# A change to a kernel

A Trainium2 kernel in Tile. Each change is traced through the code before it is run; then its result is given, and at the end why.

## The inputs

From the reference program:

~~~python
D_MODEL = 1024
BATCH = 1
SEQ = 512
DEPTH = 2
HEAD_DIM = 64
FOX_HEADS = 8
NSA_HEADS = 8
NSA_KV_HEADS = 2
NSA_GROUP = NSA_HEADS // NSA_KV_HEADS
CMP_BLOCK = 32
CMP_STRIDE = 16
CMP_HIDDEN = 4 * HEAD_DIM
SEL_BLOCK = 64
SEL_TOPK = 16
WINDOW = 512
Q_BLOCK = 128
ROPE_THETA = 500000.0
ROPE_DIM = HEAD_DIM // 4
D_FF = 4 * D_MODEL
RMS_EPS = 1e-6
FORGET_BIAS_INIT = 3.0
FORCE_SCORE = 1e6
NEG_BIG = -1e30
FOX_W = FOX_HEADS * HEAD_DIM
NSA_W = NSA_HEADS * HEAD_DIM
KV_W = NSA_KV_HEADS * HEAD_DIM
SPLITS = (FOX_W, FOX_W, FOX_W, FOX_HEADS, NSA_W, 6 * KV_W, 3 * NSA_HEADS, D_MODEL, D_MODEL)
D_IN = sum(SPLITS)
kernel_name = 'hybrid_fox_nsa_block'
_drawn_inputs = setup_inputs
def setup_inputs(seed: int = 0) -> dict:
    key = jax.random.key(seed)
    ks = jax.random.split(key, 17)
    f32 = jnp.float32
    nrm = lambda k, shape, fan_in: jax.random.normal(k, shape, f32) * fan_in ** -0.5
    return {
        'x': jax.random.normal(ks[0], (BATCH, SEQ, D_MODEL), f32),
        'norm_mix': 1.0 + 0.02 * jax.random.normal(ks[1], (DEPTH, D_MODEL), f32),
        'w_in': nrm(ks[2], (DEPTH, D_MODEL, D_IN), D_MODEL),
        'b_forget': FORGET_BIAS_INIT + 0.1 * jax.random.normal(ks[3], (DEPTH, FOX_HEADS), f32),
        'cmp_pos': 0.02 * jax.random.normal(ks[4], (DEPTH, 2, CMP_BLOCK, HEAD_DIM), f32),
        'cmp_w1': nrm(ks[5], (DEPTH, 2, CMP_BLOCK * HEAD_DIM, CMP_HIDDEN), CMP_BLOCK * HEAD_DIM),
        'cmp_b1': 0.02 * jax.random.normal(ks[6], (DEPTH, 2, CMP_HIDDEN), f32),
        'cmp_w2': nrm(ks[7], (DEPTH, 2, CMP_HIDDEN, HEAD_DIM), CMP_HIDDEN),
        'cmp_b2': 0.02 * jax.random.normal(ks[8], (DEPTH, 2, HEAD_DIM), f32),
        'w_o_fox': nrm(ks[9], (DEPTH, FOX_W, D_MODEL), FOX_W),
        'w_o_nsa': nrm(ks[10], (DEPTH, NSA_W, D_MODEL), NSA_W),
        'w_out': nrm(ks[11], (DEPTH, D_MODEL, D_MODEL), D_MODEL),
        'norm_mlp': 1.0 + 0.02 * jax.random.normal(ks[12], (DEPTH, D_MODEL), f32),
        'w_up': nrm(ks[13], (DEPTH, D_MODEL, D_FF), D_MODEL),
        'w_down': 0.5 * nrm(ks[14], (DEPTH, D_FF, D_MODEL), D_FF),
        'norm_final': 1.0 + 0.02 * jax.random.normal(ks[15], (D_MODEL,), f32),
    }
def setup_inputs(seed=0):
    import zlib
    import numpy as np
    out = dict(_drawn_inputs(seed))
    spreads = {}
    factors = {'norm_mix': 6.233,
     'b_forget': 3.511,
     'cmp_pos': 8.0,
     'cmp_b1': 8.0,
     'cmp_b2': 7.141,
     'norm_mlp': 3.565,
     'norm_final': 2.855}
    for name, (base, spread) in spreads.items():
        noise = np.random.default_rng([zlib.crc32(name.encode()), seed]).standard_normal(out[name].shape)
        drawn = base * np.exp(spread * noise) if base else spread * noise
        out[name] = __import__('jax').numpy.asarray(drawn.astype(out[name].dtype))
    for name, factor in factors.items():
        out[name] = (out[name] * factor).astype(out[name].dtype)
    return out
~~~

## The kernel

This version passes the check below. Parts that the changes do not touch are left out, as marked.

~~~python
from collections import deque
from contextlib import ExitStack
import numpy as np
import concourse.bacc as bacc
import concourse.bass as bass
import concourse.tile as tile
from concourse import mybir
from concourse.bass_utils import run_bass_kernel_spmd
F32 = mybir.dt.float32
F32R = mybir.dt.float32r
AF = mybir.ActivationFunctionType
OP = mybir.AluOpType
AX = mybir.AxisListType
L = 2
D = 1024
T = 512
KT = D // 128
NB = T // 128
# ... lines 19 to 44 left out
def constants():
# ... lines 46 to 55 left out
    t["cmask"] = np.where(ok, 0.0, NEG).astype(np.float32).reshape(128, 128)
    t["rowv"] = (q >= 31).astype(np.float32)
    cc, cs = rope_tables(np.arange(32) * 16 + 31)
    t["ccmp"] = np.concatenate([cc, cc], axis=1)
    t["scmp"] = np.concatenate([cs, cs], axis=1)
    return t
def col_blocks(w):
    k, m = w.shape
    return np.ascontiguousarray(w.reshape(k // 128, 128, m // 128, 128).transpose(2, 1, 0, 3))
def row_chunks(w):
    return np.ascontiguousarray(w.reshape(4, 2, 128, w.shape[1]).transpose(0, 2, 1, 3))
# ... lines 67 to 73 stand in the diff
        for p in range(4):
            order += [C_KA + 128 * p, C_QA + 128 * p]
        order += [C_KC, C_VC, C_KS, C_KW] + [C_QB + 128 * p for p in range(4)]
        order += [C_GA + 128 * m for m in range(8)] + [C_GB + 128 * m for m in range(8)]
        cols = np.concatenate([np.arange(c, c + 128) for c in order])
        wb.append(col_blocks(w[:, cols]))
        wva.append(row_chunks(w[:, C_VA:C_VA + 512]))
        g2 = np.concatenate([w[:, C_VS:C_VS + 128], w[:, C_VW:C_VW + 128],
                             w[:, C_F:C_F + 8], w[:, C_G:C_G + 24]], axis=1)
        wg2.append(row_chunks(g2))
        both = []
        for name in ("w_o_fox", "w_o_nsa"):
            b = col_blocks(a[name][l])
            both.append(b.reshape(4, 2, 128, 4 * 128).transpose(0, 2, 1, 3))
# ... lines 88 to 96 stand in the diff
        s["b2k"] = np.tile(a["cmp_b2"][l, 0], 2)[:, None]
        for n, i in (("pos_k", 0), ("pos_v", 1)):
            s[n] = a["cmp_pos"][l, i].reshape(16, 2, 64).transpose(1, 2, 0).reshape(128, 16)
        k2 = a["cmp_w2"][l, 0].reshape(2, 128, 64).transpose(1, 0, 2)
        s["w2k"] = np.concatenate([k2, k2], axis=2).reshape(128, 256)
        s["w2v"] = a["cmp_w2"][l, 1].reshape(2, 128, 64).transpose(1, 0, 2).reshape(128, 128)
        s["bf"] = np.broadcast_to(a["b_forget"][l], (128, 8))
        s["b2v"] = np.broadcast_to(a["cmp_b2"][l, 1], (128, 64))
# ... lines 105 to 112 stand in the diff
    d["gain"] = np.ascontiguousarray(np.stack(gains).reshape(5 * 8, 128).T, dtype=np.float32)
    cq, sq = rope_tables(np.arange(T))
    d["rope"] = np.ascontiguousarray(np.stack([cq, sq], axis=1))
    return d
def run(*gens):
    for g in gens:
        for _ in g:
            pass
class Body:
    def __init__(self, ctx, tc, nc, a):
        self.tc, self.nc, self.a = tc, nc, a
        P = lambda name, bufs, **kw: ctx.enter_context(tc.tile_pool(name=name, bufs=bufs, **kw))
        self.cp = P("cp", 1)
        self.sb = P("sb", 1)
# ... lines 127 to 139 stand in the diff
            self.nc.sync.dma_start(raw[:, :n], src)
            self.loaded.append((raw, src, n))
    def convert(self):
        nc = self.nc
        if not self.loaded:
            self.fetch()
        if not self.loaded:
            return
        raw, src, n = self.loaded.popleft()
        if self.spots:
            h, lo = self.spots.popleft()
        else:
            h = self.t("wh", [128, 1024], F32R)
            lo = self.t("wl", [128, 1024], F32R)
        nc.scalar.copy(h[:, :n], raw[:, :n])
        nc.vector.tensor_tensor(lo[:, :n], raw[:, :n], h[:, :n].bitcast(F32), op=OP.subtract)
        self.split.append((h, lo, src, n))
        self.fetch()
    def weights(self, src, n=1024):
        if not self.split:
            self.convert()
        h, lo, s, m = self.split.popleft()
        assert str(s) == str(src) and m == n, (s, src, n)
        return h, lo
    def ahead(self):
        if not self.split:
            self.convert()
    spots = ()
    raws = deque()
    def gemm(self, ps, w, k0, xs, ks=8, start=True, stop=True):
        h, lo = w
        mm = self.nc.tensor.matmul
        for i in range(ks):
            xh, xl = xs[i]
            c = slice((k0 + i) * 128, (k0 + i + 1) * 128)
            mm(ps, h[:, c], xh, start=start and i == 0, stop=False)
            mm(ps, h[:, c], xl, start=False, stop=False)
            mm(ps, lo[:, c], xh, start=False, stop=stop and i == ks - 1)
            if i == self.LEAD:
                self.ahead()
            if i % 2 == 1:
                yield
    LEAD = 1
    def block(self, src, xs, done, tag="mm"):
        w = self.weights(src)
        ps = self.p(tag)
        yield from self.gemm(ps, w, 0, xs)
        done(ps)
    def make_u(self, x, g, k):
        nc = self.nc
        h = self.t("uh", [128, T], F32R)
        lo = self.t("ul", [128, T], F32R)
        nc.scalar.activation(h, x, AF.Copy, scale=g[:, k:k + 1])
        nc.vector.scalar_tensor_tensor(lo, x, g[:, k:k + 1], h.bitcast(F32), op0=OP.mult, op1=OP.subtract)
        return h, lo
    def sumsq(self, x, acc, last=False):
        nc = self.nc
        n = x.shape[-1]
        s = self.t("tmp", [128, T], name="sq")[:, :n]
# ... lines 199 to 208 left out
        (nc.vector if last else nc.gpsimd).tensor_tensor(o, s, acc[0], op=OP.add)
# ... lines 210 to 212 left out
    def rstd(self, acc, tags=("O", "O"), wait=iter(()), exp=True, copy=True):
        nc = self.nc
        n = acc[0].shape[-1] // 128
        ps = self.p(tags[0])
# ... lines 217 to 230 left out
        for _ in range(2):
            next(wait, None)
        ps = self.p(tags[1])[:, :128 * n]
# ... lines 234 to 238 left out
        R = self.t("r", [128, T], name="R")[:, :128 * n]
        nc.scalar.copy(R, ps)
        return R, rc
    def token_proj(self, srcs, n, banks, u):
        mm = self.nc.tensor.matmul
        for c in range(4):
            first = len(srcs[c]) == 2
            parts = []
            for j in range(2):
                if len(u) <= 2 * c + j:
                    self.first_u(u, 2 * c + j)
                if first:
                    h, lo = self.weights(srcs[c][j], n)
                    parts.append((h[:, :n], lo[:, :n]))
            if not first:
                h, lo = self.weights(srcs[c][0], 2 * n)
# ... lines 255 to 257 left out
            for j in range(2):
                uh, ul = u[2 * c + j]
                h, lo = parts[j]
                first, last = c == 0 and j == 0, c == 3 and j == 1
# ... lines 262 to 269 left out
    def roped(self, ps):
        nc = self.nc
        sh = self.t("tmp", [128, T])
# ... lines 273 to 276 left out
        nc.vector.tensor_tensor(o, o, sh, op=OP.add)
# ... lines 278 to 282 left out
    def hilo(self, x, scale):
        nc = self.nc
        hl = self.t("hl", [128, 2, T], F32R)
# ... lines 286 to 288 left out
    def k_pair(self, x, fox=None):
        hl = self.hilo(x, 1.0)
# ... lines 291 to 299 left out
    def q_pair(self, x, fox=False):
        hl = self.hilo(x, 0.125)
# ... lines 302 to 347 left out
    def transposes(self, u):
# ... lines 349 to 351 left out
        for g in range(3):
            ps = self.p("PT")
            if g < 2:
                todo = [(i, g) for i in range(g, NB)]
            else:
                todo = [(3, 3), (2, 2), (3, 2)]
# ... lines 358 to 361 left out
            lo = self.t("t2", [128, T], F32R, name="ptl")
# ... lines 363 to 366 left out
    def values(self, u):
# ... lines 368 to 373 left out
        last = u.get("last", True)
        todo = [(0, 0, 0, 512), (1, 1, 0, 384), (2, 2, 128, 256), (3, 2, 0, 128)]
# ... lines 376 to 389 left out
    def out_pair(self, o):
        nc = self.nc
        h = self.t("oh", [128, T], F32R)
        lo = self.t("ol", [128, T], F32R)
# ... lines 394 to 420 left out
    def compress(self, kc, vc, small, l):
        nc, a = self.nc, self.a
        A = []
        for x, pos in ((kc, "pos_k"), (vc, "pos_v")):
            t = [self.t("t2", [128, 8, 2, 32], name="ca") for _ in range(2)]
            v = x.rearrange("p (n j r) -> p r j n", j=8, r=2)
            for half in range(2):
# ... lines 428 to 430 left out
                for h in range(2):
                    for r in range(2):
                        copy = nc.scalar.copy if half else nc.vector.tensor_copy
# ... lines 434 to 438 left out
        def load(c):
            for i in range(2 if c < 8 else 0):
                raw = self.t(("oh", "ol")[i], [128, T], name="w1")
                nc.sync.dma_start(raw, a["w1"][l, i, c].rearrange("p j m -> p (j m)"))
                loaded.append(raw)
# ... lines 444 to 473 left out
        nc.scalar.activation(x3, x3, AF.Tanh, scale=float(np.sqrt(2.0 / np.pi)))
        G = self.t("tmp", [128, 4, 64], name="G")
        nc.vector.scalar_tensor_tensor(G, x3, 1.0, g, op0=OP.add, op1=OP.mult)
        G = G.rearrange("p (c i) n -> p c i n", c=2)
# ... lines 478 to 483 left out
        ps = self.p("S")
# ... lines 485 to 494 left out
        sh = self.t("tmp", [128, 64])
# ... lines 496 to 511 left out
    def cmp_probs(self, hk, q2):
# ... lines 513 to 522 left out
        for b in range(NB):
            sl = slice(b * 128, (b + 1) * 128)
# ... lines 525 to 546 left out
        for b in range(NB):
            sl = slice(b * 128, (b + 1) * 128)
# ... lines 549 to 560 left out
    def setup(self):
# ... lines 562 to 569 left out
        self.kcz = self.cp.tile([128, 2, 2, 224], F32R, name="kcz")
        nc.gpsimd.memset(self.kcz.bitcast(F32), 0.0)
        self.vz = self.cp.tile([128, 2, 2, 128], F32R, name="vz")
        nc.gpsimd.memset(self.vz.bitcast(F32), 0.0)
    def forget(self, z):
        nc = self.nc
        f = [self.t("s32", [128, 32], name="f") for _ in range(5)]
        e, s, s2, p, m = f
        nc.vector.scalar_tensor_tensor(e, z, -1.0, z, op0=OP.mult, op1=OP.min)
        nc.scalar.activation(e, e, AF.Exp)
        nc.vector.tensor_scalar(s, e, 2.0, None, op0=OP.add)
        nc.vector.reciprocal(s, s)
        nc.vector.tensor_mul(s, s, e)
        nc.vector.tensor_mul(s2, s, s)
        nc.vector.tensor_scalar(p, s2, 1.0 / 15, None, op0=OP.mult)
        for c in (13, 11, 9, 7, 5, 3):
            nc.vector.scalar_tensor_tensor(p, p, 1.0 / c, s2, op0=OP.add, op1=OP.mult)
        nc.vector.scalar_tensor_tensor(p, p, 1.0, s, op0=OP.add, op1=OP.mult)
        nc.vector.tensor_scalar(m, z, 0.0, None, op0=OP.min)
        nc.vector.scalar_tensor_tensor(p, p, 2.0, m, op0=OP.mult, op1=OP.subtract)
        ps = self.p("S")
        for b in range(NB):
            lg = p[:, b * 8:(b + 1) * 8]
            s = slice(b * 128, (b + 1) * 128)
# ... lines 594 to 596 left out
        nc.scalar.copy(self.CC[0:8], ps[:8])
        nc.vector.tensor_sub(self.CC[32:40], ps[:8], self.CC[0:8].bitcast(F32))
    BUFS.update(th=1, s32=5, gates=1, z=1)
    def bank(self):
        return self.p(self.turn_tag())
    def turn_tag(self):
        self.turn += 1
        return ("mm", "S", "PT", "O")[self.turn % 4]
    turn = -1
    def order(self, l):
        a = self.a
        flat = lambda ap: ap.rearrange("p k c -> p (k c)")
        wb = [flat(a["wb"][l, i]) for i in range(32)]
        for c in range(4):
            s = a["wva"][l, c]
            if l == 0 and c == 0:
                yield from ((s[:, j], 512) for j in range(2))
            else:
                yield flat(s), 1024
        yield from ((flat(a["wg2"][l, c]), 576) for c in range(4))
        for i in (0, 1, 2, 3, 8, 9, 4, 5, 6, 7, 10, 12, 13, 11):
            yield wb[i], 1024
        wo = [[flat(a["wo"][l, f, m]) for m in range(4)] for f in range(2)]
        for m in range(8):
            yield wb[16 + m], 1024
            if m % 2 == 1:
                yield wo[0][m // 2], 1024
            if m in (1, 3):
                yield wb[14 + m // 2], 1024
        yield from ((wb[24 + m], 1024) for m in range(8))
# ... lines 627 to 634 stand in the diff
        va = [self.p(t) for t in ("S", "S", "PT", "PT")]
        src = [[a["wva"][l, c].rearrange("p j m -> p (j m)")] for c in range(4)]
        if l == 0:
            src[0] = [a["wva"][l, 0][:, j] for j in range(2)]
        g = self.token_proj(src, 512, va, u)
        for _ in range(6 if l else 8):
            next(g)
        self.R, self.rc = R, rc = self.rstd(self.acc, ("O", "O"), wait=g)
        run(g)
        small = self.small
        g2 = [self.p(t) for t in ("mm", "mm", "O", "O")]
        g = self.token_proj([[a["wg2"][l, c].rearrange("p j m -> p (j m)")] for c in range(4)], 288, g2, u)
        VF = []
        for b in range(NB):
            v = self.t("va", [128, 8, 128], F32R, name="vf")
            pv = va[b].rearrange("p (h d) -> p h d", h=8)
            nc.scalar.activation(v[:, :, :64], pv, AF.Copy, scale=rc[:, b:b + 1])
            nc.vector.scalar_tensor_tensor(v[:, :, 64:], pv, rc[:, b:b + 1], v[:, :, :64].bitcast(F32),
                                           op0=OP.mult, op1=OP.subtract)
            VF.append(v)
        run(g)
# ... lines 656 to 658 left out
        rch = self.t("s4", [128, NB], name="rch")
        nc.vector.tensor_scalar(rch, rc, 0.5, None, op0=OP.mult)
        for b in range(NB):
            pv = g2[b][:, :256].rearrange("p (h d) -> p h d", h=4)
            r = rc[:, b:b + 1]
            nc.vector.scalar_tensor_tensor(z[:, b], g2[b][:, 256:264], r, small[:, OFF["bf"]:OFF["bf"] + 8],
                                           op0=OP.mult, op1=OP.add)
            nc.scalar.activation(th[:, b], g2[b][:, 264:288], AF.Tanh, scale=rch[:, b:b + 1])
            nc.scalar.activation(VN[:, b, :, :64], pv, AF.Copy, scale=r)
            nc.vector.scalar_tensor_tensor(VN[:, b, :, 64:], pv, r, VN[:, b, :, :64].bitcast(F32),
                                           op0=OP.mult, op1=OP.subtract)
        self.gates = gt = self.t("gates", [128, NB, 3, 8])
        nc.vector.tensor_scalar(gt, th.rearrange("p b (h c) -> p b c h", c=3), 0.5, 0.5, op0=OP.mult, op1=OP.add)
        for b in range(NB):
            nc.vector.tensor_scalar(gt[:, b, 0], gt[:, b, 0], self.const("rowv")[:, b:b + 1], None, op0=OP.mult)
        self.CRS = self.t("crs", [128, 2, T])
        nc.sync.dma_start(self.CRS, a["rope"])
        for i in range(2):
            nc.gpsimd.tensor_tensor(self.CRS[:, i], self.CRS[:, i], R, op=OP.mult)
        self.forget(z.rearrange("p b h -> p (b h)"))
        st = {}
        def proj(i, key, fn, tag="mm"):
            def done(ps):
                st[key] = fn(ps)
            return self.block(wb[i], u, done, tag)
        def fox_unit(h):
            p, e = divmod(h, 2)
            un = dict(q=lambda: st["qa", p][0][:, e], qx=lambda: st["qa", p][1][e], k=lambda: st["ka", p][:, e], O=[None],
                      ready=lambda: ("qa", p) in st and ("ka", p) in st,
                      v=lambda b: VF[b][:, h])
            def after():
                if e == 0:
                    st["oa", p] = self.t("tmp2", [128, T], name="o")
                self.out_half(un["O"][0], st["oa", p], e)
# ... lines 693 to 735 left out
        def half(kind, m, w):
            xs = ya if kind == 0 else yb
# ... lines 738 to 740 left out
        def gate_tanh(ps, tag="tmp"):
            s = self.t(tag, [128, T], name="gate")
            nc.vector.tensor_mul(s, ps, R)
            nc.scalar.activation(s, s, AF.Tanh, scale=0.5)
            return s
        def gated(m0):
            for m in (m0, m0 + 1):
                yield from proj(16 + m, ("ga", m), gate_tanh)
            w = self.weights(a["wo"][l, 0, m0 // 2].rearrange("p i c -> p (i c)"))
            for m in (m0, m0 + 1):
                yield from half(0, m, w)
                nc.vector.scalar_tensor_tensor(MA[m // 2][:, m % 2], st["ga", m], 1.0, st["y"],
                                               op0=OP.add, op1=OP.mult)
        def fill2():
            yield from beside(cmp_gen(0), gated(0))
            yield from qproj(2)
            yield from gated(2)
            yield from qproj(3)
            yield from beside(cmp_gen(1), gated(4))
            yield from gated(6)
            for m in range(8):
                yield from proj(24 + m, ("gb", m), lambda ps: gate_tanh(ps, ("oh", "ol")[m % 2]))
# ... lines 763 to 767 left out
        yb = [st["ob", p] for p in range(4)]
        mixed = []
        def mix():
            y = MA[len(mixed) // 2][:, len(mixed) % 2]
            h = self.t("oh", [128, T], F32R)
            lo = self.t("ol", [128, T], F32R)
            nc.scalar.activation(h, y, AF.Copy, scale=0.5)
            nc.vector.scalar_tensor_tensor(lo, y, 0.5, h.bitcast(F32), op0=OP.mult, op1=OP.subtract)
            mixed.append((h, lo))
        for m in range(8):
            if m % 2 == 0:
                w = self.weights(a["wo"][l, 1, m // 2].rearrange("p i c -> p (i c)"))
            run(half(1, m, w))
            t, y = st["gb", m], MA[m // 2][:, m % 2]
            nc.vector.scalar_tensor_tensor(t, t, 1.0, st["y"], op0=OP.add, op1=OP.mult)
# ... lines 783 to 787 left out
        x = [self.t("t2", [128, T], name="x") for _ in range(KT)]
# ... lines 789 to 791 left out
        gm = self.gain[:, 16 * l + 8:16 * l + 16]
        u = []
        for m in range(8):
            ps = self.bank()
            w = self.weights(a["wout"][l, m].rearrange("p k c -> p (k c)"))
            run(self.gemm(ps, w, 0, mixed))
            nc.vector.tensor_add(x[m], x[m], ps)
            u.append(self.make_u(x[m], gm, m))
            acc = self.sumsq(x[m], acc, m == 7)
        return self.mlp(l, x, u, acc, gm)
# ... lines 802 to 881 stand in the diff
        nc, a = self.nc, self.a
        n = T // 2
        spots = []
        for _ in range(2):
            t = self.t("kd", [128, 2, 1024], F32R, name="wkd")
            spots.append((t[:, 0], t[:, 1]))
        for tag in ("va", "va", "q2"):
            spots.append(tuple(self.t(tag, [128, 1024], F32R, name="w" + tag) for _ in range(2)))
        t = self.t("vn", [128, 2, 1024], F32R, name="wvn")
        spots.append((t[:, 0], t[:, 1]))
        spots = deque(spots)
        self.spots = spots
        ws = []
        xs = [[(h[:, s], lo[:, s]) for h, lo in acts] for s in (slice(0, n), slice(n, T))]
        def weigh():
            ws.append(self.weights(wdn[len(ws)].rearrange("p k c -> p (k c)")))
        def products(f, m):
            if f == 0 and m:
                weigh()
            ps = self.bank()[:, :n]
            if f == 0 and m == 0:
                weigh()
                yield from self.gemm(ps, ws[0], 0, xs[f][:7], ks=7, stop=False)
                p1 = self.bank()[:, :n]
                weigh()
                yield from self.gemm(p1, ws[1], 0, xs[f][:7], ks=7, stop=False)
                yield from self.gemm(ps, ws[0], 7, xs[f][7:], ks=1, start=False)
                add(f, 0, ps)
                yield from self.gemm(p1, ws[1], 7, xs[f][7:], ks=1, start=False)
                add(f, 1, p1)
            else:
                yield from self.gemm(ps, ws[m], 0, xs[f])
                add(f, m, ps)
        def add(f, m, ps):
# ... lines 916 to 918 left out
            nc.scalar.activation(xm, xm, AF.Copy, scale=self.gain[:, 32 + m:33 + m])
        def out(f, wait):
            R, _ = self.rstd(acc[f], (self.turn_tag(), self.turn_tag()), wait=wait, exp=False, copy=f == 0)
            for k, w in ((0, 1), (1, 1), (2, 2), (4, 2), (6, 2)):
                y = self.t("t2", [128, 2, n], name="y")[:, :w]
                for j in range(w):
                    eng = nc.gpsimd if f == 0 and k + j in (0, 3, 5, 7) else nc.vector
                    eng.tensor_tensor(y[:, j], x[k + j][:, f * n:(f + 1) * n], R, op=OP.mult)
                nc.sync.dma_start(a["yT"][f, :, k:k + w], y)
        acc = [[], []]
        run(chain(*[products(0, m) for m in (0, 2, 3, 4, 5, 6, 7)]))
        rest = chain(*[products(1, m) for m in range(8)])
        for _ in range(6):
            next(rest)
        out(0, rest)
        run(rest)
        out(1, iter(()))
    FOX_FILL = 1.8
    NSA_FILL = 0.95
    BUFS.update(tmp2=1)
    WARM = 10
    def load_small(self, l):
        if l < L:
            self.small = self.t("small", [128, N_SMALL])
            self.nc.sync.dma_start(self.small, self.a["small"][l])
    def first_u(self, u, k):
        x = self.t("t2", [128, T], name="x")
        self.nc.sync.dma_start(x, self.a["xT"][k])
        u.append(self.make_u(x, self.gain[:, :8], k))
        self.acc = self.sumsq(x, self.acc, k == KT - 1)
    def go(self):
# ... lines 950 to 954 left out
        ones = self.t("tmp", [128, 128], name="ones")
        nc.vector.memset(ones, 1.0)
        ps = self.p("PT")
        for _ in range(self.WARM):
            nc.tensor.matmul(ps[:, :128], ones, ones, start=True, stop=True)
        warm = self.t("s4", [128, 1], name="warm")
        nc.scalar.activation(warm, ones[:, :1], AF.Exp)
        self.xs = [self.dp.tile([128, T], F32, name=f"xs{k}") for k in range(KT)]
        self.x_src = [a["xT"][k] for k in range(KT)]
        self.acc, u = [], []
        self.plan = deque(x for l in range(L) for x in self.order(l))
        self.loaded, self.split = deque(), deque()
        self.raws = deque(("e", "e"))
# ... lines 968 to 977 stand in the diff
        t34h = b.t("vn", [128, 2, 4, 256], F32R, name="t34")
        one = lambda tag: b.t(tag, [128, 4, 256], F32R, name="b_" + tag)
# ... lines 980 to 987 stand in the diff
            for i in (p, p + 4):
                t = b.t("t2", [128, T], name="bs")
                V.scalar_tensor_tensor(t, self.x[i], self.gm[:, i:i + 1], R, op0=OP.mult, op1=OP.mult)
                q.append(t)
                yield
            (b11, b12), (b21, b22) = ((t[:, :256], t[:, 256:]) for t in q)
            t12, t34 = (b.t("t2", [128, 2, 256], name="ts") for _ in range(2))
            V.tensor_tensor(t12[:, 0], b12, b11, op=OP.subtract)
            V.tensor_tensor(t12[:, 1], b22, t12[:, 0], op=OP.subtract)
            yield
            V.tensor_tensor(t34[:, 0], b12, b22, op=OP.subtract)
            V.tensor_tensor(t34[:, 1], b21, t12[:, 1], op=OP.subtract)
            yield
            A = nc.scalar
            A.copy(t12h[:, :, p], t12)
            A.copy(t34h[:, :, p], t34)
            A.copy(h11[:, p], b11)
            A.copy(h21[:, p], b21)
            A.activation(h22[:, p], b22, AF.Copy, scale=-1.0)
            f = lambda ap: ap.bitcast(F32)
            V.tensor_tensor(t12l[:, :, p], t12, f(t12h[:, :, p]), op=OP.subtract)
            yield
            V.tensor_tensor(t3l[:, p], t34[:, 0], f(t34h[:, 0, p]), op=OP.subtract)
            V.tensor_tensor(t4l[:, p], t34[:, 1], f(t34h[:, 1, p]), op=OP.subtract)
            yield
            V.tensor_tensor(l11[:, p], b11, f(h11[:, p]), op=OP.subtract)
            V.tensor_tensor(l21[:, p], b21, f(h21[:, p]), op=OP.subtract)
# ... lines 1015 to 1120 stand in the diff
def beside(a, b):
    for _ in b:
        next(a, None)
        yield
    yield from a
def alternate(a, b):
    live = [a, b]
    while live:
        for g in list(live):
            try:
                next(g)
            except StopIteration:
                live.remove(g)
# ... lines 1134 to 1140 stand in the diff
    with tile.TileContext(nc) as tc, ExitStack() as ctx:
        Body(ctx, tc, nc, a).go()
    return nc
def kernel(**inputs):
    arrays = layout({k: np.asarray(v) for k, v in inputs.items()})
    nc = build(arrays)
    r = run_bass_kernel_spmd(nc, [arrays], core_ids=[0])
    y = np.asarray(r.results[0]["yT"])
    return np.ascontiguousarray(y.transpose(0, 3, 2, 1)).reshape(1, T, D)
~~~

## The check

Each version is built for the chip and then run in the instruction-level simulator with its race detector on. The run must end, and the outputs must be finite and agree with the reference within bounds. A version can fail by a data race, a semaphore race, a deadlock, NaN or inf, wrong values, a read of memory that it has not written, or a refusal by the build. The simulator fills memory that was never written with NaN and refuses most reads of bytes that still belong to an earlier tile. Tile gives a tile its slot at its first write; tiles of one tag take their slots in the order in which the code first writes them, while other ready work may be reordered; a deadlock over slots is found when the kernel is built.

## Change 1, to the kernel above

~~~diff
--- before.py
+++ after.py
@@ -67,7 +67,7 @@
 def layout(a):
     d = {}
     d["xT"] = np.ascontiguousarray(a["x"].reshape(T, D).T.reshape(KT, 128, T))
-    wb, wva, wg2, wo, wout, wup, wdn, wd2, w1, small = ([] for _ in range(10))
+    wb, wva, wg2, wo, wout, wup, wdn, wds, w1, small = ([] for _ in range(10))
     for l in range(L):
         w = a["w_in"][l]
         order = []
@@ -88,9 +88,16 @@
         wo.append(np.stack(both))
         wout.append(col_blocks(a["w_out"][l]))
         wup.append(col_blocks(a["w_up"][l]))
-        wdn.append(col_blocks(a["w_down"][l][3072:]))
-        b = a["w_down"][l][:3072].reshape(6, 4, 128, 4, 2, 128)
-        wd2.append(b.transpose(0, 3, 2, 4, 1, 5).reshape(6, 4, 128, 1024))
+        wd = a["w_down"][l]
+        wdn.append(col_blocks(wd[:1024]))
+        kp = lambda r, p: (wd[r:r + 256 * p].reshape(p, 2, 128, 8, 128).transpose(3, 2, 1, 0, 4)
+                           .reshape(8, 128, 256 * p))
+        wds.append([kp(1024 * c, 4) for c in (1, 2)])
+        if l + 1 < L:
+            wd3 = kp(3072, 3)
+            wdt = (wd[3840:].reshape(2, 128, 2, 4, 128).transpose(2, 1, 3, 0, 4).reshape(2, 128, 1024))
+        else:
+            wde = col_blocks(wd[3072:])
         w1.append(a["cmp_w1"][l].reshape(2, 8, 2, 128, 256).transpose(0, 1, 3, 2, 4))
         s = {}
         s["b1"] = a["cmp_b1"][l].reshape(2, 2, 128).transpose(2, 1, 0).reshape(128, 4)
@@ -105,8 +112,9 @@
         small.append(np.concatenate([s[n] for n in COLS], axis=1))
     st = lambda v: np.ascontiguousarray(np.stack(v), dtype=np.float32)
     d["wb"], d["wva"], d["wg2"], d["wo"] = st(wb), st(wva), st(wg2), st(wo)
-    d["wout"], d["wup"], d["wdn"], d["wd2"], d["w1"], d["small"] = (
-        st(v) for v in (wout, wup, wdn, wd2, w1, small))
+    d["wout"], d["wup"], d["wdn"], d["wds"], d["w1"], d["small"] = (
+        st(v) for v in (wout, wup, wdn, wds, w1, small))
+    d["wd3"], d["wdt"], d["wde"] = st(wd3), st(wdt), st(wde)
     c = constants()
     d["const"] = np.ascontiguousarray(np.concatenate([c[n] for n in CONST], axis=1), dtype=np.float32)
     gains = [a["norm_mix"][0], a["norm_mlp"][0], a["norm_mix"][1], a["norm_mlp"][1], a["norm_final"]]
@@ -127,13 +135,13 @@
         self.ps = P("ps", 2, space=bass.MemoryType.PSUM)
         self.dp = P("dp", 1, space=bass.MemoryType.DRAM)
     BUFS = dict(raw=2, wh=2, wl=2, uh=8, ul=8, oh=8, ol=8, va=4, kd=2, q2=3, vn=1, e=2, t2=12, tmp=3,
-                hl=1, r=1, crs=1, small=1, cc=1, s4=6, big=1, kcz=1, g4=2)
+                hl=1, r=1, crs=2, small=1, cc=1, s4=6, big=1, kcz=1, g4=2)
     def t(self, tag, shape, dt=F32, name=None):
         return self.sb.tile(shape, dt, name=name or tag, tag=tag, bufs=self.BUFS[tag])
     def p(self, tag):
         return self.ps.tile([128, 512], F32, name="ps_" + tag, tag=tag, bufs=2)
     def fetch(self):
-        if self.plan:
+        if self.plan and self.plan[0] is not None:
             src, n, *tag = self.plan.popleft()
             tag = tag[0] if tag else self.raws.popleft() if self.raws else "raw"
             raw = self.t(tag, [128, 1024], name="raw")
@@ -627,8 +635,12 @@
         yield from ((wo[1][m], 1024) for m in range(4))
         yield from ((flat(a["wout"][l, m]), 1024) for m in range(8))
         yield from ((flat(a["wup"][l, j]), 1024) for j in range(self.PLAIN))
-        yield from ((a["wd2"][l, c, m], 1024, *(("crs",) if 4 * c + m > 5 else ())) for c in range(6) for m in range(4))
-        yield from ((flat(a["wdn"][l, m]), 1024, *(("crs",) if m == 0 else ())) for m in range(8))
+        yield from ((flat(a["wdn"][l, m]), 1024) for m in range(8))
+        yield None
+        if l + 1 < L:
+            yield from ((a["wdt"][m], 1024, "e") for m in range(2))
+        else:
+            yield from ((flat(a["wde"][m]), 1024, *(("e",) if m < 2 else ())) for m in range(8))
     def layer(self, l, u):
         nc, a = self.nc, self.a
         wb = a["wb"][l].rearrange("m p k c -> m p (k c)")
@@ -802,80 +814,113 @@
     PLAIN = 8
     def mlp(self, l, x, u, acc, gm):
         nc, a = self.nc, self.a
+        S = Pairs(self, l, x, gm)
+        c4 = lambda: self.t("crs", [128, 2, T], name="c")
+        def plain(c, out):
+            for i in range(2):
+                h = self.t("oh", [128, T], F32R)
+                lo = self.t("ol", [128, T], F32R)
+                nc.scalar.copy(h, c[:, i])
+                nc.vector.tensor_tensor(lo, c[:, i], h.bitcast(F32), op=OP.subtract)
+                out.append((h, lo))
+                yield
         R = None
         pend = []
         acts = []
-        def act(ps):
-            t = self.t("tmp", [128, T])
-            nc.vector.scalar_tensor_tensor(t, ps, 0.0, R, op0=OP.max, op1=OP.mult)
-            h = self.t("oh", [128, T], F32R)
-            lo = self.t("ol", [128, T], F32R)
-            nc.scalar.activation(t, t, AF.Square)
-            nc.scalar.copy(h, t)
-            nc.vector.tensor_tensor(lo, t, h.bitcast(F32), op=OP.subtract)
-            acts.append((h, lo))
-        def down(c, m, w):
-            ps = self.bank()
-            yield from self.gemm(ps, w, 4 * (m % 2), acts[4 * c:4 * c + 4], ks=4)
-            nc.vector.tensor_add(x[m], x[m], ps)
-        def downs():
-            for c in range(6):
-                for m in range(8):
-                    if m % 2 == 0:
-                        w = self.weights(a["wd2"][l, c, m // 2])
-                    yield lambda: run(down(c, m, w))
-        S = Strassen(self, l, x, gm)
-        D = downs()
-        raws = [None] * 16
-        g0 = self.PLAIN // 2
-        S.load(g0)
+        def act(ps, half):
+            c = half[0][:, half[1]]
+            nc.vector.scalar_tensor_tensor(c, ps, 0.0, R, op0=OP.max, op1=OP.mult)
+            nc.scalar.activation(c, c, AF.Square)
+            if half[1]:
+                run(plain(half[0], acts))
+        halves = []
+        S.load(0)
         for j in range(self.PLAIN):
             ps = self.bank()
             w = self.weights(a["wup"][l, j].rearrange("p k c -> p (k c)"))
             run(self.gemm(ps, w, 0, u))
-            if R is None and j == 0:
-                pend.append(ps)
+            if j % 2 == 0:
+                c = c4()
+            pend.append((ps, (c, j % 2)))
+            if j == 0:
                 continue
             if R is None:
                 R, _ = self.rstd(acc, (self.turn_tag(), self.turn_tag()))
                 prep = S.prepare(R)
-                for p in pend:
-                    act(p)
-            act(ps)
-            for _ in range(3):
-                next(prep, None)
-        conv = S.convert(g0)
-        for i in range(12):
-            next(D)()
-            if i < 7:
-                next(prep, None)
-                next(prep, None)
-            elif i == 7:
-                run(prep)
-            else:
+            for p in pend:
+                act(*p)
+            pend = []
+            next(prep, None)
+            next(prep, None)
+        def downs():
+            for m in range(8):
+                ps = self.bank()
+                w = self.weights(a["wdn"][l, m].rearrange("p k c -> p (k c)"))
+                yield from self.gemm(ps, w, 0, acts)
+                nc.vector.tensor_add(x[m], x[m], ps)
+                yield
+        D = downs()
+        chunks = [S.chunk(c, 4) for c in (1, 2)]
+        if l + 1 < L:
+            chunks.append(S.chunk(3, 3))
+        conv = S.convert(0)
+        for i in range(40):
+            next(D)
+            if i % 5 in (0, 4):
+                for _ in range(4):
+                    next(prep, None)
+            if i == 32:
+                S.load(1)
+            if i % 5 == 2 and i > 10:
                 next(conv, None)
                 next(conv, None)
-            if i == 10:
-                S.load(g0 + 1)
+        run(prep)
         run(conv)
-        for g, n in zip(range(g0, 16), (2, 2, 3, 3, 4, 4, 4, 4, 4, 4, 2, 0)):
-            S.load(g + 2)
-            S.unit(g, D, n, acts)
+        todo = S.todo
+        up = lambda g: S.up(g, c4)
+        last = []
+        c = up(4)
+        todo.append(S.combos(c, chunks[0], 0))
+        for p, g in enumerate((5, 6, 7)):
+            c = up(g)
+            todo.append(S.combos(c, chunks[0], p + 1))
+        c = up(8)
+        S.down(chunks[0])
+        todo.append(S.combos(c, chunks[1], 0))
+        for p, g in enumerate((9, 10, 11)):
+            c = up(g)
+            todo.append(S.combos(c, chunks[1], p + 1))
+        c = up(12)
+        S.down(chunks[1])
+        if l + 1 < L:
+            todo.append(S.combos(c, chunks[2], 0))
+            for p, g in enumerate((13, 14)):
+                c = up(g)
+                todo.append(S.combos(c, chunks[2], p + 1))
+            c = up(15)
+            todo.append(plain(c, last))
+            S.down(chunks[2])
+        else:
+            todo.append(plain(c, last))
+            for g in (13, 14, 15):
+                c = up(g)
+                todo.append(plain(c, last))
+        S.flush()
         u_next = []
-        acts = acts[24:]
         if l + 1 < L:
             acc = []
             self.load_small(l + 1)
             for m in range(8):
                 ps = self.bank()
-                w = self.weights(a["wdn"][l, m].rearrange("p k c -> p (k c)"))
-                run(self.gemm(ps, w, 0, acts))
+                if m % 4 == 0:
+                    w = self.weights(a["wdt"][m // 4])
+                run(self.gemm(ps, w, 2 * (m % 4), last, ks=2))
                 nc.vector.tensor_add(x[m], x[m], ps)
                 acc = self.sumsq(x[m], acc, m == 7)
                 u_next.append(self.make_u(x[m], self.gain[:, 16 * l + 16:16 * l + 24], m))
                 nc.scalar.dma_start(self.xs[m], x[m])
         else:
-            self.last(x, acts, a["wdn"][l])
+            self.last(x, last, a["wde"])
         self.acc = acc
         return u_next
     def last(self, x, acts, wdn):
@@ -968,10 +1013,26 @@
         for l in range(L):
             u = self.layer(l, u)
             self.x_src = self.xs
-class Strassen:
+class Pairs:
     def __init__(self, body, l, x, gm):
         self.b, self.nc, self.l, self.x, self.gm = body, body.nc, l, x, gm
-        self.raw, self.ops = {}, {}
+        self.raw, self.ops, self.src = {}, {}, []
+        self.done = 0
+        self.todo = deque()
+        wup, wds = body.a["wup"][l], body.a["wds"][l]
+        flat = lambda m: wup[m].rearrange("p k c -> p (k c)")
+        up = lambda g: self.src.append((flat(2 * g + 1), flat(2 * g), 4))
+        up(4)
+        for c, gs in ((0, (5, 6, 7, 8)), (1, (9, 10, 11, 12))):
+            for g in gs:
+                up(g)
+            for i in range(4):
+                self.src.append((wds[c, 2 * i + 1], wds[c, 2 * i], 4))
+        for g in (13, 14, 15):
+            up(g)
+        if l + 1 < L:
+            for i in range(4):
+                self.src.append((body.a["wd3"][2 * i + 1], body.a["wd3"][2 * i], 3))
     def prepare(self, R):
         b, nc = self.b, self.nc
         t12h, t12l = (b.t("kd", [128, 2, 4, 256], F32R, name="t12") for _ in range(2))
@@ -980,8 +1041,9 @@
         t3l, t4l, h11, l11 = (one("va") for _ in range(4))
         h21, l21, h22 = (one("q2") for _ in range(3))
         l22 = one("hl")
-        self.xs = [(h11, l11), (t12h[:, 0], t12l[:, 0]), (t12h[:, 1], t12l[:, 1]), (t34h[:, 1], t4l),
-                   (t34h[:, 0], t3l), (h21, l21), (h22, l22)]
+        xs = [(h11, l11), (t12h[:, 0], t12l[:, 0]), (t12h[:, 1], t12l[:, 1]), (t34h[:, 1], t4l),
+              (t34h[:, 0], t3l), (h21, l21), (h22, l22)]
+        self.xs = [[(h[:, p], lo[:, p]) for p in range(4)] for h, lo in xs]
         V = nc.vector
         for p in range(4):
             q = []
@@ -1015,106 +1077,159 @@
             yield
             V.scalar_tensor_tensor(l22[:, p], b22, -1.0, f(h22[:, p]), op0=OP.mult, op1=OP.subtract)
             yield
-    def load(self, g):
-        if g < 16:
+    def chunk(self, c, n):
+        return [[None] * n for _ in range(7)]
+    def combos(self, c, xs, p):
+        b, nc = self.b, self.nc
+        V, A = nc.vector, nc.scalar
+        f = lambda ap: ap.bitcast(F32)
+        pair = lambda tag, dt=F32R: b.t(tag, [128, 2, 256], dt, name="k_" + tag)
+        t13, t24 = (pair("tmp", F32) for _ in range(2))
+        b11, b12, b21, b22 = (c[:, i, s] for i in range(2) for s in (slice(0, 256), slice(256, T)))
+        V.tensor_tensor(t13[:, 0], b12, b11, op=OP.subtract)
+        V.tensor_tensor(t13[:, 1], b12, b22, op=OP.subtract)
+        V.tensor_tensor(t24[:, 0], b22, t13[:, 0], op=OP.subtract)
+        V.tensor_tensor(t24[:, 1], b21, t24[:, 0], op=OP.subtract)
+        h13, h24 = pair("oh"), pair("oh")
+        A.copy(h13, t13)
+        A.copy(h24, t24)
+        yield
+        l13, l24 = pair("ol"), pair("ol")
+        V.tensor_tensor(l13, t13, f(h13), op=OP.subtract)
+        V.tensor_tensor(l24, t24, f(h24), op=OP.subtract)
+        yield
+        q = b.t(("wh", "wl")[p % 2], [128, 4, 256], F32R, name="k_q")
+        z = pair("t2")
+        A.copy(q[:, :2], c[:, :, :256])
+        A.activation(z[:, 0], b22, AF.Copy, scale=-1.0)
+        yield
+        V.tensor_tensor(q[:, 2:], c[:, :, :256], f(q[:, :2]), op=OP.subtract)
+        V.scalar_tensor_tensor(z[:, 1], b22, -1.0, f(z[:, 0]), op0=OP.mult, op1=OP.subtract)
+        for i, hl in enumerate(((q[:, 0], q[:, 2]), (h13[:, 0], l13[:, 0]), (h24[:, 0], l24[:, 0]),
+                                (h24[:, 1], l24[:, 1]), (h13[:, 1], l13[:, 1]), (q[:, 1], q[:, 3]),
+                                (z[:, 0], z[:, 1]))):
+            xs[i][p] = hl
+        yield
+    def flush(self):
+        while self.todo:
+            run(self.todo.popleft())
+    def load(self, k):
+        if k < len(self.src):
             b = self.b
-            self.raw[g] = []
-            for m in (2 * g + 1, 2 * g):
-                t = b.t(("e", "raw")[g % 2], [128, 1024], name="raw")
-                self.nc.sync.dma_start(t, b.a["wup"][self.l, m].rearrange("p k c -> p (k c)"))
-                self.raw[g].append(t)
-    def convert(self, g):
-        if g == 16:
+            *rows, p = self.src[k]
+            self.raw[k] = []
+            for r in rows:
+                t = b.t(("e", "raw")[k % 2], [128, 1024], name="raw")[:, :256 * p]
+                self.nc.sync.dma_start(t, r)
+                self.raw[k].append(t)
+    ORDER = (3, 0, 1, 2, 5, 4, 6)
+    def convert(self, k):
+        if k >= len(self.src):
             return
         b, nc = self.b, self.nc
-        r1, r2 = self.raw.pop(g)
-        a11, a12, a21, a22 = r1[:, :512], r1[:, 512:], r2[:, :512], r2[:, 512:]
-        s1, s2, s3, s4 = (b.t("t2", [128, 512], name="s") for _ in range(4))
-        G = nc.gpsimd
-        G.tensor_tensor(s1, a21, a22, op=OP.add)
-        G.tensor_tensor(s3, a11, a21, op=OP.add)
-        ops = self.ops[g] = []
-        for i, src in enumerate((a11, s1, s2, a12, s3, a22, s4)):
+        r1, r2 = self.raw.pop(k)
+        n = 128 * self.src[k][2]
+        a11, a12, a21, a22 = r1[:, :n], r1[:, n:], r2[:, :n], r2[:, n:]
+        ops = self.ops[k] = {}
+        V, G = nc.vector, nc.gpsimd
+        for i in self.ORDER:
             if i == 2:
-                nc.vector.tensor_tensor(s2, s1, a11, op=OP.add)
-                nc.vector.tensor_tensor(s4, s2, a12, op=OP.add)
-            h = b.t("uh", [128, 512], F32R, name="sh")
-            lo = b.t("ul", [128, 512], F32R, name="sl")
+                V.tensor_tensor(a22, a22, a11, op=OP.add)
+            elif i == 6:
+                V.tensor_tensor(a22, a22, a12, op=OP.add)
+            src = {0: a11, 4: a21, 5: a12}.get(i, a22)
+            h = b.t("uh", [128, 512], F32R, name="sh")[:, :n]
+            lo = b.t("ul", [128, 512], F32R, name="sl")[:, :n]
             nc.scalar.copy(h, src)
-            nc.vector.tensor_tensor(lo, src, h.bitcast(F32), op=OP.subtract)
-            ops.append((h, lo))
-            yield
-    def product(self, ps, g, i, new):
-        h, lo = self.ops[g][(0, 1, 2, 5, 4, 3, 6)[i]]
-        xh, xl = self.xs[i]
+            V.tensor_tensor(lo, src, h.bitcast(F32), op=OP.subtract)
+            ops[i] = (h, lo)
+            if i == 3:
+                G.dma_start(a22, a21, accum_op=OP.add)
+                G.dma_start(a21, a11, accum_op=OP.add)
+            yield
+    def product(self, ps, k, i, xs, new):
+        h, lo = self.ops[k][i]
+        n = len(xs[i])
         def mm(w, x, **kw):
             self.nc.tensor.matmul(ps, w, x, skip_group_check=True, **kw)
-        for p in range(4):
+        for p in range(n):
             c = slice(p * 128, (p + 1) * 128)
-            mm(h[:, c], xh[:, p], start=new and p == 0, stop=False)
-            mm(h[:, c], xl[:, p], start=False, stop=False)
-            mm(lo[:, c], xh[:, p], start=False, stop=p == 3)
-    def unit(self, g, D, n, acts):
+            xh, xl = xs[i][p]
+            mm(h[:, c], xh, start=new and p == 0, stop=False)
+            mm(h[:, c], xl, start=False, stop=False)
+            mm(lo[:, c], xh, start=False, stop=p == n - 1)
+    def unit(self, xs, out):
         b, nc = self.b, self.nc
-        V, A, G = nc.vector, nc.scalar, nc.gpsimd
-        conv = self.convert(g + 1)
-        todo = iter(range(n))
-        def between():
-            if next(todo, None) is not None:
-                next(D)()
-        def product(i, onto=None):
-            ps = b.bank()[:, :256] if onto is None else onto
-            self.product(ps, g, i, onto is None)
-            return ps
+        A = nc.scalar
+        k = self.done
+        self.done += 1
+        self.load(k + 2)
+        if k == len(self.src) - 2:
+            b.plan.popleft()
+            b.fetch()
+        conv = self.convert(k + 1)
         bank = lambda: b.bank()[:, :256]
-        p1 = product(0)
-        c1 = b.t("tmp", [128, T], name="c1")
-        c2 = b.t("tmp", [128, T], name="c2")
-        yz = b.t("tmp2", [128, 2, 256], name="y")
+        def product(ps, i, new=False):
+            self.product(ps, k, i, xs, new)
+        def side():
+            next(conv, None)
+            while self.todo and next(self.todo[0], StopIteration) is StopIteration:
+                self.todo.popleft()
+        yz = b.t("tmp2", [128, 2, 256], name="yz")
         y, z = yz[:, 0], yz[:, 1]
-        q = bank()
-        A.activation(q, p1, AF.Copy, scale=-1.0)
-        next(conv, None)
-        p5 = product(1)
-        next(conv, None)
-        between()
-        product(2, q)
+        a, q, n = bank(), bank(), bank()
+        product(a, 0, True)
+        A.activation(q, a, AF.Copy, scale=-1.0)
+        side()
+        product(n, 1, True)
+        A.copy(z, n)
+        side()
+        product(q, 2)
         A.activation(y, q, AF.Copy, scale=-1.0)
-        next(conv, None)
-        product(5, p1)
-        A.activation(c1[:, :256], p1, AF.Relu)
-        next(conv, None)
-        between()
-        product(4, q)
+        side()
+        product(a, 5)
+        out(0, a)
+        side()
+        product(q, 4)
         r = bank()
         A.copy(r, q)
-        A.copy(z, p5)
-        V.tensor_tensor(c2[:, 256:], z, q, op=OP.add)
-        next(conv, None)
-        between()
-        product(3, r)
-        A.activation(c2[:, :256], r, AF.Relu)
-        pair = [None, None]
-        self.act(c2, pair, 0)
-        next(conv, None)
-        product(6, p5)
-        V.tensor_tensor(c1[:, 256:], y, p5, op=OP.subtract)
-        self.act(c1, pair, 1)
-        acts += pair
-        next(conv, None)
-        between()
+        out(1, q, z)
+        side()
+        product(n, 6)
+        out(2, n, y)
+        side()
+        product(r, 3)
+        out(3, r)
+        side()
         for _ in conv:
             pass
-    def act(self, c, pair, i):
-        b, nc = self.b, self.nc
-        h = b.t("oh", [128, T], F32R)
-        lo = b.t("ol", [128, T], F32R)
-        d = c[:, 256:]
-        nc.scalar.activation(d, d, AF.Relu)
-        nc.scalar.activation(c, c, AF.Square)
-        nc.scalar.copy(h, c)
-        nc.gpsimd.tensor_tensor(lo, c, h.bitcast(F32), op=OP.subtract)
-        pair[i] = (h, lo)
+    def up(self, g, c4):
+        V, A = self.nc.vector, self.nc.scalar
+        c = c4()
+        def out(i, ps, s=None):
+            if i == 0:
+                A.activation(c[:, 1, :256], ps, AF.Relu)
+            elif i == 1:
+                V.tensor_tensor(c[:, 0, 256:], s, ps, op=OP.add)
+            elif i == 2:
+                V.tensor_tensor(c[:, 1, 256:], s, ps, op=OP.subtract)
+                A.activation(c[:, :, 256:], c[:, :, 256:], AF.Relu)
+            else:
+                A.activation(c[:, 0, :256], ps, AF.Relu)
+                A.activation(c, c, AF.Square)
+        self.unit(self.xs, out)
+        return c
+    def down(self, xs):
+        self.flush()
+        V = self.nc.vector
+        for m in range(4):
+            x2, x1 = self.x[2 * m], self.x[2 * m + 1]
+            def out(i, ps, s=None):
+                xa = (x1[:, :256], x2[:, 256:], x1[:, 256:], x2[:, :256])[i]
+                if s is not None:
+                    V.tensor_tensor(xa, xa, s, op=OP.add)
+                V.tensor_tensor(xa, xa, ps, op=OP.subtract if i == 2 else OP.add)
+            self.unit(xs, out)
 def chain(*gens):
     for g in gens:
         yield from g
@@ -1134,7 +1249,7 @@
             else:
                 yield
 def build(arrays):
-    nc = bacc.Bacc("TRN2", target_bir_lowering=False, num_devices=1)
+    nc = bacc.Bacc("TRN2", target_bir_lowering=False, num_devices=1, dynamic_dma_scratch_size=8192)
     a = {k: nc.dram_tensor(k, v.shape, mybir.dt.from_np(v.dtype), kind="ExternalInput").ap()
          for k, v in arrays.items()}
     a["yT"] = nc.dram_tensor("yT", (2, 128, KT, T // 2), F32, kind="ExternalOutput").ap()
~~~

### Trace

1. Hunks, in order.
- `layout`: `wdn` becomes rows 0..1023 of `w_down`; new `wds` (rows 1024..3071), `wd3`, `wdt` (layer 0), `wde` (layer 1).
- `BUFS`: `crs` 1→2. `fetch` stops at a `None` in the plan.
- `order`: `wdn`, `None`, then `wdt` or `wde`, the first two on tag `e`.
- `mlp`: activations land in `crs` tiles; 8 plain downs; then `up`, `combos`, `down`.
- `Pairs`: `src` list; `combos` (tags `tmp`, `oh`, `ol`, `wh`, `wl`, `t2`); in-place `convert` with two accumulating GpSimd DMAs; `unit` on banks `a, q, n, r`.
- `build`: DMA scratch set to 8192.

2. Does `src` match the order of units? `src` is up 4; up 5..8; 4 downs; up 9..12; 4 downs; up 13..15; 4 downs for layer 0 only. `mlp` calls `unit` in that order. The lengths are 24 and 20.

3. Layouts. `kp` yields [m, k, half, p, col], where half 0 is row block 2p and half 1 is block 2p+1. So `r[:, :n]` pairs with `c[:, 0]` and `r[:, n:]` with `c[:, 1]`.
- `up` loads `r1 = flat(2g+1)` and writes outputs 0 and 2 to `c[:, 1]`, so `c[:, i]` is block 2g+i.
- Chunk 0 is g=4..7, blocks 8..15, rows 1024..2047. Chunk 1 is g=8..11.
- `wd3` covers 3072..3839 (g=12..14).
- `wdt` is [m//4, k, m%4, kb, col], which `k0 = 2 * (m % 4)`, `ks=2` reads for g=15.
- Layer 1 has `last` = blocks 24..31 against `wde`.
Every row of `w_down` is used once.

4. Operands in `convert`. In the order (3,0,1,2,5,4,6): op 3 is the original a22. The DMAs then make a22 = a21+a22 and a21 = a11+a21. Op 0 is a11, op 1 is s1, op 2 is s1+a11, op 5 is a12, op 4 is s3, op 6 is s2+a12. The old map `(0, 1, 2, 5, 4, 3, 6)` gave products 0..6 the operands a11, s1, s2, a22, s3, a12, s4, which is the same assignment.

5. Are the DMAs legal and ordered? The Trainium skill, "DMA: Bandwidth & Descriptors", ties accumulation to GpSimd-issued DMAs. It warns that two DMAs through one engine are not ordered and that another DMA's write that lands between an accumulate's read and its write is lost.
- The first DMA writes a22 after `nc.scalar.copy(h, src)` and the subtract read it.
- The second writes a21, which the first reads.
- All four are accesses of the tile `r2` with plain slices, so each pair is a tracked dependence with a generated wait.
- Operands are fp32 SBUF on 128 partitions, with each destination element named once.
Whether 8192 bytes of scratch hold these descriptors, the Trainium skill does not say. Each DMA is 128 rows of at most 2 KiB.

6. Algebra of `unit`. With T1=b12−b11, T2=b22−T1, T3=b12−b22, T4=b21−T2, `combos` lists (b11, T1, T2, T4, T3, b21, −b22), as `prepare` does.
- out 0 = a11·b11 + a12·b21 = C11.
- y = a11·b11 − s2·T2.
- z is s1·T1, copied before product 6 adds to `n`.
- out 1 = z + q = C22; out 2 = y − n = C12; out 3 = r = C21.
`down` maps these to `x1[:, :256]`, `x2[:, 256:]`, `x1[:, 256:]`, `x2[:, :256]`, with `x1 = x[2m+1]` matching `wds[c, 2i+1]`. For i=2 it adds y and subtracts the bank, which gives C12.

7. Does `prepare` read an `x` that a down has already updated? It yields 8 times per p, so x[p] and x[p+4] are read at steps 8p+1 and 8p+2.
- The PLAIN loop gives 7×2 = 14 steps (x0, x4, x1, x5).
- i=0 gives steps 15..18 (x2, x6); i=4 gives 19..22; i=5 gives 23..26 (x3, x7).
- `downs` yields 5 times per m, so x[m] is updated at i=5m+4: x0 at 4, x1 at 9, x3 at 19, x7 at 39.
All reads precede the updates, and 40 steps finish D.

8. Seeded banks. `q` and `r` are written by ScalarE, then accumulated with `start=False`. The Trainium skill, "PSUM — Partial Sum Buffer", says this adds only where the written-bit is set. The column ranges `rstd` writes are in lines left out. After it come 6 + 8 full-width `gemm` groups over four tags of two slots. These set the bits the seeds need; the later `start=True` products write only `a` and `n`, on tags other than those of `q` and `r`. Each unit takes one tile per tag, so two slots suffice.

9. `uh`/`ul` (8 slots). `u` is dead after the PLAIN loop. Unit k holds 7. Side 1 takes the spare for new op 3. Sides 2..7 follow products 1, 2, 5, 4, 6, 3, and each needs one slot freed by an already issued product. No cycle forms.

10. Tags held by a chunk until its `down` ends.
- `oh`/`ol`: 2 per p, 8 of 8. `acts` is dead once D ends. Chunk 1's first `combos` is appended after `S.down(chunks[0])`. Layer 0's tail is 6 + 2 from `plain` = 8; layer 1's is 8.
- `wh`/`wl`: 2 of 2 each. `ahead()` at m=7 finds `loaded` empty and `plan[0]` None, so no weight tile occupies them. `weights(wdt)` comes after the last `down`.
- `t2`: 8 `x` + 4 `z` = 12 of 12; `convert` no longer takes `t2`.
- `tmp`: 2 of 3. `tmp2`: one `yz` per unit, all readers inside the unit.
These counts are tight but none exceeds its pool.

11. `crs` (2 slots). `combos` has 4 yields and the next unit has 7 sides, so c(g) is released during up(g+1). This also fills `xs[i][p]` before `down`. c(8) waits through `down` in one slot and up(9) takes the other. All four quarters of `c` are written before `Square` reads the whole tile.

12. `e`/`raw` (2 each). `S.load(1)` at i=32 falls in m=6, after `ahead` converted `wdn[7]`, so `raw` is free. `load(k+2)` reuses the slots of raw[k], converted in unit k−1. The pop of `None` is at k=22 or 18, both even; raw[k] on `e` is already converted and nothing further loads there. For layer 0, m=0 converts `wdt[0]` and then `wdt[1]`; m=4 converts the next `wva` into the slot freed after m=3.

13. Space. `crs` grows by 4 KiB per partition. The scratch falls to 8 KiB from the 16 KiB that the Trainium skill, "SBUF — State Buffer", lists. New tiles are no larger than their tags' existing 2 or 4 KiB. The full total cannot be formed from the printed lines.

14. Weighing. No certain fault was found in values, slots or first reads. The riskiest new access is `G.dma_start(a21, a11, accum_op=OP.add)` against the first DMA's read of a21. It is closed by both being tracked slices of the tile made in `load`, issued after op 3's reads under `if i == 3`. The remaining risks are a build refusal over the smaller scratch or the accumulating DMA, then a seeded bank with clear bits. The version is expected to pass.

Verdict before the run: it passes the check (chance of passing: 73 in 100).

### Result

The version passed the check.

## Why change 1 passed

A near version deadlocked:

~~~text
DeadlockException: Deadlock detected!
Tile raw_7683 (needed by I-7684, InstDMACopy from kernel.py::1126) is waiting for a slot of tag 'e' of pool 'sb' (bufs=2); all of that tag's slots are held by raw_7522, raw_7681.
Tile wh_7992 (needed by I-7994, InstTensorCopy from kernel.py::162) is waiting for a slot of tag 'wh' (without tag= or offset=, a tile's tag is its name) of pool 'sb' (bufs=2); all of that tag's slots are held by k_q_7600, k_q_7912.
Tile raw_8120 (needed by I-8121, InstDMACopy from kernel.py::1126) is waiting for a slot of tag 'raw' (without tag= or offset=, a tile's tag is its name) of pool 'sb' (bufs=2); all of that tag's slots are held by raw_7837, raw_7839.
[cut]
~~~

From that version to this one:

~~~diff
--- before.py
+++ after.py
@@ -893,6 +893,4 @@
         c = up(12)
         S.down(chunks[1])
-        self.plan.popleft()
-        self.fetch()
         if l + 1 < L:
             todo.append(S.combos(c, chunks[2], 0))
@@ -902,5 +900,4 @@
             c = up(15)
             todo.append(plain(c, last))
-            self.ahead()
             S.down(chunks[2])
         else:
@@ -1168,4 +1165,7 @@
         self.done += 1
         self.load(k + 2)
+        if k == len(self.src) - 2:
+            b.plan.popleft()
+            b.fetch()
         conv = self.convert(k + 1)
         bank = lambda: b.bank()[:, :256]
~~~

The tightest place is `wh`/`wl`. `combos` parks `k_q` tiles there through `("wh", "wl")[p % 2]`, and they stay held until that chunk's `down` ends. A four-pair chunk fills both slots of both tags; layer 0's last chunk fills both `wh` slots (p=0 and p=2). The deciding rule is the checker's: a tile waits for a slot at its first write, and a tag's tiles are first written in code order.

The near version ran `self.ahead()` before `S.down(chunks[2])`. That asks for a third `wh` tile while the down that frees the two is still unissued. The message shows `wh_7992` waiting on `k_q_7600, k_q_7912`.

It also ran `self.plan.popleft()` and `self.fetch()` right after `S.down(chunks[1])`. That puts `wdt[0]` into an `e` slot while `load` still needs both `e` slots for later even k. The message shows `raw_7683` waiting on `raw_7522, raw_7681`, the first likely `wdt[0]`. The two waits close one cycle: `wdt[0]` leaves `e` only when it is converted into a `wh` tile, that tile waits for `S.down(chunks[2])` to free a `k_q`, and that down's first unit (k=20) needs the load that is waiting for `e`. The `raw` wait likely follows from these.

Here `fetch` stops at `None`, and `if k == len(self.src) - 2:` pops it at k=22 (layer 0) and k=18 (layer 1), after the last `e` load is converted. The first `wh` tile then comes from `self.weights(a["wdt"][m // 4])`, after the last `down`. The deadlock was found at build, so no program existed. The accumulating DMAs are not run on a chip.

The trace in hindsight. Steps 10 and 12 decided it: `weights(wdt)` comes after the last `down`, and the pop of `None` falls at k=22 or 18 with `e` free. These are two of the three waits printed from the near version's message.

Step 8 noted that the column ranges `rstd` writes are in left-out lines, and step 13 could not form the space total. The result settles that the build accepts `dynamic_dma_scratch_size=8192`, the accumulating GpSimd DMAs and the space. It also settles that the seeded banks `q` and `r` accumulate in the simulator. Whether the smaller scratch holds those descriptors on a chip is not run.

To carry over. When a change borrows a prefetch tag such as `wh` or `e` for tiles that live across several units, count that tag's holders at each prefetch call. Check that the work that frees a slot does not itself wait, through this tag or another, on the tile that asks for the slot.
